# A change to a kernel

A Trainium2 kernel in raw Bass for eight cores. Each change is traced through the code before it is run; then its result is given, and at the end why.

## The inputs

From the reference program:

~~~python
D_MODEL = 1024
BATCH = 8
SEQ = 4096
DEPTH = 2
DEC_BATCH = 8
DEC_SEQ = 64
PAST_LEN = 1024
Q_BLOCK = 128
FOX_HEADS = 8
FOX_HEAD_DIM = 64
FOX_DIM = FOX_HEADS * FOX_HEAD_DIM
CONV_DIM = 512
CONV_WIDTH = 3
GMLP_CHUNK = 128
GMLP_GROUPS = 8
GMLP_DIM = D_MODEL
GMLP_GROUP_DIM = GMLP_DIM // GMLP_GROUPS
MEM_LEN = 256
MEM_HEADS = 4
MEM_HEAD_DIM = 128
MEM_DIM = MEM_HEADS * MEM_HEAD_DIM
D_FF = ((8 * D_MODEL + 3 * 256 - 1) // (3 * 256)) * 256
N_EVEN = (DEPTH + 1) // 2
N_ODD = DEPTH // 2
DEEPNORM_ALPHA = (2 * DEPTH) ** 0.25
DEEPNORM_BETA = (8 * DEPTH) ** -0.25
LN_EPS = 1e-5
EVEN_SPLITS = (FOX_DIM, 2 * FOX_DIM, 3 * FOX_DIM, 3 * FOX_DIM + FOX_HEADS,
               3 * FOX_DIM + FOX_HEADS + CONV_DIM, 3 * FOX_DIM + FOX_HEADS + 2 * CONV_DIM)
EVEN_IN_DIM = 3 * FOX_DIM + FOX_HEADS + 3 * CONV_DIM
def setup_inputs(seed: int = 0) -> dict:
    key = jax.random.key(seed)
    ks = iter(jax.random.split(key, 40))
    nrm = lambda shape, s=1.0: jax.random.normal(next(ks), shape, jnp.float32) * s
    d = D_MODEL
    return {
        'x_prompt': nrm((BATCH, SEQ, d)),
        'x_sample': nrm((DEC_BATCH, DEC_SEQ, d)),
        'cache_fox_k': nrm((N_EVEN, DEC_BATCH, PAST_LEN, FOX_HEADS, FOX_HEAD_DIM)),
        'cache_fox_v': nrm((N_EVEN, DEC_BATCH, PAST_LEN, FOX_HEADS, FOX_HEAD_DIM)),
        'cache_fox_logf': jax.nn.log_sigmoid(nrm((N_EVEN, DEC_BATCH, PAST_LEN, FOX_HEADS)) + 2.5),
        'state_conv': nrm((N_EVEN, DEC_BATCH, CONV_WIDTH - 1, CONV_DIM), 0.5),
        'cache_mem_k': nrm((DEPTH, DEC_BATCH, MEM_LEN, MEM_HEADS, MEM_HEAD_DIM)),
        'cache_mem_v': nrm((DEPTH, DEC_BATCH, MEM_LEN, MEM_HEADS, MEM_HEAD_DIM)),
        'mem_prompt': nrm((BATCH, MEM_LEN, d)),
        'w_in_even': nrm((N_EVEN, d, EVEN_IN_DIM), d ** -0.5),
        'b_forget': jax.random.uniform(next(ks), (N_EVEN, FOX_HEADS), jnp.float32, 1.0, 4.0),
        'conv_w': nrm((N_EVEN, CONV_WIDTH, CONV_DIM), CONV_WIDTH ** -0.5),
        'w_out_even': nrm((N_EVEN, FOX_DIM + CONV_DIM, d), (FOX_DIM + CONV_DIM) ** -0.5 * DEEPNORM_BETA),
        'w_in_odd': nrm((N_ODD, d, 2 * GMLP_DIM), d ** -0.5),
        'b_in_odd': nrm((N_ODD, 2 * GMLP_DIM), 0.02),
        'gmlp_norm_g': 1.0 + nrm((N_ODD, GMLP_DIM), 0.02),
        'gmlp_norm_b': nrm((N_ODD, GMLP_DIM), 0.02),
        'gmlp_w_s': nrm((N_ODD, GMLP_GROUPS, GMLP_CHUNK, GMLP_CHUNK), GMLP_CHUNK ** -0.5),
        'gmlp_b_s': 1.0 + nrm((N_ODD, GMLP_GROUPS, GMLP_CHUNK), 0.02),
        'w_out_odd': nrm((N_ODD, GMLP_DIM, d), GMLP_DIM ** -0.5 * DEEPNORM_BETA),
        'mem_w_q': nrm((DEPTH, d, MEM_DIM), d ** -0.5),
        'mem_w_k': nrm((DEPTH, d, MEM_DIM), d ** -0.5),
        'mem_w_v': nrm((DEPTH, d, MEM_DIM), d ** -0.5),
        'mem_w_o': nrm((DEPTH, MEM_DIM, d), MEM_DIM ** -0.5 * DEEPNORM_BETA),
        'ffn_w_gate': nrm((DEPTH, d, D_FF), d ** -0.5),
        'ffn_w_up': nrm((DEPTH, d, D_FF), d ** -0.5),
        'ffn_w_down': nrm((DEPTH, D_FF, d), D_FF ** -0.5 * DEEPNORM_BETA),
        'ln_g': 1.0 + nrm((DEPTH, 3, d), 0.02),
        'ln_b': nrm((DEPTH, 3, d), 0.02),
    }
~~~

## The kernel

This version passes the check below. Parts that the changes do not touch are left out, as marked.

~~~python
import contextlib
from dataclasses import dataclass
import numpy as np
import concourse.bass as bass
import concourse.mybir as mybir
from concourse.bass_utils import run_bass_kernel_spmd
F32 = mybir.dt.float32
BF16 = mybir.dt.bfloat16
AF = mybir.ActivationFunctionType
ALU = mybir.AluOpType
NTILE = 8
SMP = 8
ALPHA = float((2 * 2) ** 0.25)
EPS = 1e-5
MSC = float(128 ** -0.5)
TOK = 4160
WSPEC = {
    'win0': (1024, 3080), 'wout0': (1024, 1024), 'win1': (1024, 2048), 'wout1': (1024, 1024),
}
for _l in range(2):
    WSPEC[f'mq{_l}'] = (1024, 512); WSPEC[f'mk{_l}'] = (1024, 512); WSPEC[f'mv{_l}'] = (1024, 512)
    WSPEC[f'mo{_l}'] = (512, 1024)
    WSPEC[f'fg{_l}'] = (1024, 2816); WSPEC[f'fu{_l}'] = (1024, 2816); WSPEC[f'fd{_l}'] = (2816, 1024)
BIG = 210944
class Counts:
    def __init__(self, known):
        self.known = known
        self.at = {}
        self.n = {}
        self.bank = {}
    def mark(self, sem, key, by):
        self.n[sem] = self.n.get(sem, 0) + by
        self.at[sem, key] = self.n[sem]
        return by
class Lane:
    def __init__(self, e, name, sems, counts):
        self.e = e
        self.name = name
        self.sems = sems
        self.counts = counts
        self.seen = {}
    def wait_ge(self, sem, key):
        if not self.counts.known:
            return
        v = self.counts.known[sem, key]
        if v > self.seen.get(sem, 0):
            self.seen[sem] = v
            self.e.wait_ge(self.sems[sem], v)
    def done(self, key):
        return self.sems[self.name], self.counts.mark(self.name, key, 1)
    def landed(self, sem, key):
        return self.sems[sem], self.counts.mark(sem, key, 16)
# ... lines 53 to 62 left out
ORDER = [0, SMP, 1, 2, 3, 4, 5, 6, 7]
TAG = {t: ORDER.index(t) for t in ORDER}
def cols_of(t):
    return (4096, 64) if t == SMP else (t * 512, 512)
FFN_TILES = [(i * 384, 384) for i in range(10)] + [(3840, 320)]
XSEQ = [(t, s) for t in ORDER for s in range(1 if t == SMP else 4)]
XIDX = {k: i for i, k in enumerate(XSEQ)}
XSLOT = {k: i % 2 for i, k in enumerate(XSEQ)}
STGSEQ = [(p, t, s) for t in ORDER for p in ('kt', 'vt') for s in range(1 if t == SMP else 4)]
STGIDX = {k: i for i, k in enumerate(STGSEQ)}
PIECES = [(4096, 64, SMP)] + [(t * 512 + j * 256, 256, t) for t in range(NTILE) for j in range(2)]
def piece_stages(u):
    out = [(('lx', u), -0.60)]
    for m in range(4):
        out += [(('wo', u, m, q), 0.02 + 0.13 * m + 0.03 * q) for q in range(4)]
    out += [(('st', u, 0), 0.62), (('sub', u, 0, 0), 0.64), (('rs', u, 0), 0.66), (('sub', u, 0, 1), 0.66), (('mul', u, 0, 0), 0.72),
            (('mul', u, 0, 1), 0.75), (('aff', u, 0, 0), 0.78), (('xb', u, 0), 0.79), (('aff', u, 0, 1), 0.82), (('xb', u, 1), 0.83)]
    for m in range(2):
        out += [(('mq', u, m, q), 1.0 + 0.07 * m + 0.015 * q) for q in range(4)]
    for h in range(4):
        out += [(('sm', u, h), 1.17 + 0.12 * h), (('om', u, h), 1.23 + 0.12 * h)]
    for m in range(4):
        out += [(('mo', u, m, q), 1.67 + 0.05 * m + 0.02 * q) for q in range(2)]
    out += [(('st', u, 1), 1.92), (('sub', u, 1, 0), 1.94), (('rs', u, 1), 1.96), (('sub', u, 1, 1), 1.96), (('mul', u, 1, 0), 2.02),
            (('mul', u, 1, 1), 2.05), (('aff', u, 1, 0), 2.08), (('aff', u, 1, 1), 2.11), (('sp', u), 2.13)]
    return out
def attention_order():
    steps = [(t, c, b) for t in range(NTILE) for c in range(4) for b in range(4 * t + 4)]
    n = len(steps)
    turn = (n - 18) / 16.5
    begin = [18 + turn * u for u in range(15)] + [n, n + 0.62 * turn]
    for u, (_, _, t) in enumerate(PIECES):
        assert t == SMP or u >= 15 or begin[u] >= 8 * (t + 1) * (t + 2) + 7
    places = {}
    for u in range(len(PIECES)):
        for k, (stage, at) in enumerate(piece_stages(u)):
            places.setdefault(max(18 if u < 3 else 0, int(begin[u] + at * turn)), []).append((begin[u] + at * turn, u, k, stage))
    for u, (_, _, t) in enumerate(PIECES[1:15], 1):
        at = max(begin[u] - 0.5 * turn, 8 * (t + 1) * (t + 2) + 4)
        places.setdefault(int(at), []).append((at, u, 0, ('lc', u)))
    out = [('bias', 0), ('aug', 0, 0), ('aug', 0, 1), ('aug', 0, 2), ('aug', 0, 3)]
    out += [('qt', 0, c) for c in range(4)]
    for g, (t, c, b) in enumerate(steps):
        if b == 0 and c == 0 and t == 1:
            out += [('mem', 'T', 0)] + [('mem', p, l) for l in range(2) for p in ('k', 'v')] + [('mem', 's', 0)]
        if b == 0 and c == 1 and t + 1 < NTILE:
            out.append(('bias', t + 1))
        if b == 0 and c > 0 and t + 1 < NTILE:
            out += [('qt', t + 1, c - 1), ('aug', t + 1, c - 1)]
        if b == 0 and c == 0 and t > 0:
            out += [('qt', t, 3), ('aug', t, 3)]
        out.append(('S', g))
        out += [p[3] for p in sorted(places.pop(g, []))]
        if g >= 2:
            out.append(('PV', g - 2))
            if steps[g - 2][1] == 3 and steps[g - 2][2] == 4 * steps[g - 2][0] + 3:
                out.append(('cs', steps[g - 2][0]))
    out += [('PV', n - 2), ('PV', n - 1), ('cs', 7), ('lc', 15), ('lc', 16), ('free',)]
    for g in sorted(places):
        out += [p[3] for p in sorted(places[g])]
    return steps, out
STEPS, ATT = attention_order()
def ffn_order(l):
    out = []
    n = len(FFN_TILES)
    def norm_of(i):
        at = {3: [('st', i)], 4: [('sub', i, 0)], 5: [('rs', i), ('sub', i, 1)], 6: [('mul', i, 0)], 7: [('mul', i, 1)]}
        for c in range(8):
            at.setdefault(7 + c, []).append(('aff', i, c))
        if l == 0:
            at[15] = [('sp', i)]
        else:
            for s in range(3):
                at[16 + 2 * s] = [('y', i, s)]
        return at
    for i in range(n):
        out.append(('ld', i))
        at = norm_of(i - 1) if i > 0 else {}
        for f in range(22):
            out.append(('gu', i, f))
            out += at.get(f, [])
        if i == n - 1:
            out.append(('free',))
        for m in range(8):
            out.append(('dn', i, m))
    for f, stages in sorted(norm_of(n - 1).items()):
        out += stages
    return out
def gmlp_order():
# ... lines 152 to 154 left out
    for i in range(last + 1):
# ... lines 156 to 158 left out
        if t is None:
            out.append(('free', 1))
        else:
            out.append(('ld', t))
        for s in range(4):
            if s < nsub:
                out.append(('v', t, s))
            if q is not None:
                if s < 2:
                    out.append(('mul', q, 1, s))
                out += [('aff', q, 1, 2 * s), ('aff', q, 1, 2 * s + 1)]
        if q is not None:
            out.append(('sp', q))
        if t is not None:
            out.append(('lx', t))
        if p is not None:
            out.append(('st', p, 0))
        for c in range(8):
            if t is not None:
                out.append(('u', t, c))
            if c == 0 and t is not None:
                out.append(('vs', t))
            if c == 1:
                if p is not None:
                    out += [('sub', p, 0, 0), ('rs', p, 0), ('sub', p, 0, 1)]
                if t is not None:
                    out.append(('vr', t))
            if c == 3 and p is not None:
                out.append(('mul', p, 0, 0))
# ... lines 188 to 211 left out
GMLP = gmlp_order()
FFN = [ffn_order(0), ffn_order(1)]
def build_once(known):
    nc = bass.Bass("TRN2", target_bir_lowering=False)
    din = lambda name, shape: nc.dram_tensor(name, list(shape), F32, kind="ExternalInput").ap()
    dout = lambda name, shape: nc.dram_tensor(name, list(shape), F32, kind="ExternalOutput").ap()
# ... lines 218 to 232 left out
    hid = lambda name, shape, dt: nc.dram_tensor(name, list(shape), dt, kind="Internal").ap()
    XD = [hid(f'x_{k}', (128, 8, TOK), F32) for k in range(4)]
    QD = hid('q_d', (128, 4, 4096), BF16); CVD = hid('cv_d', (128, 4, 4096), BF16); ATD = hid('at_d', (128, 4, 4096), BF16)
    MKD = hid('mk_d', (128, 4, 256), BF16); MVD = hid('mv_d', (128, 2, 512), BF16)
    counts = Counts(known)
    es = contextlib.ExitStack()
    with es:
        sb = lambda name, shape, dt: es.enter_context(nc.sbuf_tensor(name, list(shape), dt))
# ... lines 241 to 244 left out
        PS = [es.enter_context(nc.psum_tensor(f'ps{i}', [128, 512], F32)) for i in range(8)]
        def view(off, shape, dt):
            n = int(np.prod(shape))
            a = big[:, off // 2: off // 2 + n] if dt == BF16 else big[:, off // 2: off // 2 + 2 * n].bitcast(F32)
            if len(shape) == 2:
                return a.rearrange("p (a b) -> p a b", a=shape[0])
            if len(shape) == 3:
                return a.rearrange("p (a b c) -> p a b c", a=shape[0], b=shape[1])
            return a
        KT = view(0, (4, 4096), BF16)
# ... lines 255 to 279 left out
        FR = [view(209152 + i * 64, (4, 4), F32) for i in range(2)]
# ... lines 281 to 291 left out
        catA = [view(147456 + i * 4096, (4, 512), BF16) for i in range(2)]
        Pb = [view(156032 + i * 2048, (2, 512), BF16) for i in range(4)]
        aug = view(164224, (4, 384), BF16)
        QT = view(167296, (4, 512), BF16)
        QM = view(171392, (4, 256), BF16); OM = view(173440, (4, 256), BF16)
        PM = [view(175488 + i * 1024, (2, 256), BF16) for i in range(2)]
        Nu = view(177536, (512,), F32); De = view(179584, (512,), F32); Rc = view(181632, (512,), F32); Rm0 = view(183680, (256,), F32)
# ... lines 299 to 303 left out
        HT = view(135168, (22, 384), BF16)
# ... lines 305 to 318 left out
        UT = view(108544, (8, 512), BF16); VN = view(116736, (4, 1024), BF16); GT = view(124928, (8, 512), BF16)
# ... lines 320 to 347 left out
        sems = {n: es.enter_context(nc.semaphore('s_' + n)) for n in names}
        block = es.enter_context(nc.Block())
        def tensor_program(pe):
# ... lines 351 to 353 left out
            def claim(b, key, *by):
                for who, k in freed.get(b, ()):
                    pe.wait_ge(who, k)
                freed[b] = by
                counts.bank[key] = b
                return PS[b]
            def rotate(banks, key, *by):
                i = turn.get(banks, 0)
                turn[banks] = i + 1
                return claim(banks[i % len(banks)], key, *by)
            def chain(out, ks, lhs, rhs, first, last):
                for kc in ks:
                    i = mm(out, lhsT=lhs(kc), rhs=rhs(kc), start=(kc == first), stop=(kc == last))
                return i
            def moments(ln, n, N, banks):
                pe.wait_ge('pool', ('sum', ln))
                b6 = rotate(banks, ('mean', ln), ('dve', ('mu', ln)))
                b7 = rotate(banks, ('msq', ln), ('dve', ('var', ln)))
                mm(b6[:, 0:n], lhsT=inv_b[:, :], rhs=N.sbf[:, 0:n], start=True, stop=True)
                mm(b7[:, 0:n], lhsT=inv_b[:, :], rhs=N.qbf[:, 0:n], start=True, stop=True).then_inc(*pe.done(('st', ln)))
            ALL = tuple(range(8))
            def xpose(i, subs):
                t = ORDER[i]
                sw = 64 if t == SMP else 128
                for s in subs:
                    slot = XSLOT[t, s]
                    pe.wait_ge(f'xi{slot}', ('x', t, s))
                    for half in range(2):
                        ps = rotate(ALL, ('xin', t, s, half), ('act', ('xin', t, s, half)))
                        for q in range(4):
                            c = half * 4 + q
                            last = tr(out=ps[:, q * 128:q * 128 + sw], in_=xin[slot][0:sw, c * 128:(c + 1) * 128], identity=ident[0:sw, 0:sw])
                        last.then_inc(*pe.done(('xin', t, s, half)))
# ... lines 387 to 477 left out
            SB = ((0, 1), (2, 3))
            FILL = (6, 7)
            TAIL = (6, 7, 0, 1, 2, 3)
            def fill_bank(u, part, key, *by):
                return rotate(TAIL, key, *by) if u >= 15 else claim(6 + part, key, *by)
            for it in ATT:
# ... lines 484 to 553 left out
                elif kind == 'sm':
                    _, u, h = it
                    _, n, t = PIECES[u]
                    K = memKTs0 if t == SMP else memKT0
# ... lines 558 to 560 left out
                    for mb in range(2):
                        last = mm(ps[:, mb * n:(mb + 1) * n], lhsT=K[:, h, mb * 128:(mb + 1) * 128], rhs=QM[:, h, 0:n], start=True, stop=True)
                    last.then_inc(*pe.done(('sm', u, h)))
                elif kind == 'om':
                    _, u, h = it
                    _, n, t = PIECES[u]
                    V = memVs0 if t == SMP else memV0
# ... lines 568 to 572 left out
                    for mb in range(2):
                        last = mm(ps[:, n:2 * n], lhsT=ones_b[:, :], rhs=PM[h % 2][:, mb, 0:n], start=(mb == 0), stop=(mb == 1))
                    last.then_inc(*pe.done(('om', u, h)))
                elif kind == 'mo':
                    _, u, m, q = it
                    n = PIECES[u][1]
                    if q == 0:
                        pe.wait_ge('wt4', ('mo0', 0))
                        pm_ = fill_bank(u, 1, ('proj', (u, 0, 1), m), ('dve', ('res', (u, 0, 1), m)))
                        pe.wait_ge('dve', ('om', u, 3))
                    ch = 2 * m + q
                    last = chain(pm_[:, q * n:(q + 1) * n], range(4), lambda kc: mo0[:, kc, ch * 128:(ch + 1) * 128], lambda kc: OM[:, kc, 0:n], 0, 3)
# ... lines 585 to 668 left out
            for it in GMLP:
# ... lines 670 to 721 left out
                elif kind == 'sm':
                    h = it[2]
                    K = memKTs1 if t == SMP else memKT1
# ... lines 725 to 729 left out
                elif kind == 'om':
                    h = it[2]
                    V = memVs1 if t == SMP else memV1
# ... lines 733 to 750 left out
        def scalar_program(act):
            bank = lambda key: PS[counts.bank[key]]
            run = act.e.activation
            def stage(key, n_rows):
                i = STGIDX[key]
                act.wait_ge('pe', key)
                if key[0] == 'vt':
                    act.wait_ge('dve', key)
                if i >= 4:
                    act.wait_ge(f'so{i % 4}', STGSEQ[i - 4])
                act.e.copy(out=stg[i % 4][0:n_rows, :], in_=bank(key)[0:n_rows, :]).then_inc(*act.done(key))
            def square(ln, m, n, x, N, prior):
                act.wait_ge('dve', ('res', ln, m))
                if m >= 2:
                    act.wait_ge('pool', ('qa', ln, max(1, m - 2)))
                elif prior is not None:
                    act.wait_ge('pool', ('sum', prior))
                run(out=N.sq[m % 2][:, 0:n], in_=x[:, m, 0:n], func=AF.Square).then_inc(*act.done(('sq', ln, m)))
            def deviation(ln, n, N):
                act.wait_ge('dve', ('var', ln))
                run(out=N.rstd[:, 0:n], in_=N.var[:, 0:n], func=AF.Ln, bias=EPS).then_inc(*act.done(('lnv', ln)))
                act.wait_ge('act', ('lnv', ln))
                run(out=N.rstd[:, 0:n], in_=N.rstd[:, 0:n], func=AF.Exp, scale=-0.5).then_inc(*act.done(('rstd', ln)))
            def affine(ln, n, x, l, k, c):
                act.wait_ge('dve', ('nrm', ln, c // 4))
                run(out=x[:, c, 0:n], in_=x[:, c, 0:n], func=AF.Identity, bias=lnb(l, k, c), scale=lng(l, k, c)).then_inc(*act.done(('aff', ln, c)))
            def evict_x(i, subs):
                t = ORDER[i]
                sw = 64 if t == SMP else 128
                for s in subs:
                    for half in range(2):
                        act.wait_ge('pe', ('xin', t, s, half))
                        if i > 0:
                            act.wait_ge('x0s', ORDER[i - 1])
                            act.wait_ge('dve', ('xb', ORDER[i - 1], 0 if ORDER[i - 1] == SMP else 3))
                        act.e.copy(out=xTa[:, half * 4:half * 4 + 4, s * 128:s * 128 + sw],
                                   in_=four(bank(('xin', t, s, half))[:, :])[:, :, 0:sw]).then_inc(*act.done(('xin', t, s, half)))
# ... lines 788 to 793 left out
            for i, t in enumerate(ORDER):
# ... lines 795 to 816 left out
                act.wait_ge('dve', ('f', t))
                run(out=lt, in_=lt, func=AF.Exp, scale=-1.0).then_inc(*act.done(('fe', t)))
                act.wait_ge('act', ('fe', t))
                run(out=lt, in_=lt, func=AF.Ln, bias=1.0).then_inc(*act.done(('fl', t)))
                for cc in range(4):
                    act.wait_ge('pe', ('h', t, cc))
# ... lines 823 to 828 left out
                    act.wait_ge('act', 'colsB')
                    run(out=ca[cc % 2][:, 0:n], in_=pre[cc % 2][:, 0:n], func=AF.Copy, scale=cwcol(0, cc)).then_inc(*act.done(('ca', t, cc)))
                if t == SMP:
                    for j in range(4):
# ... lines 833 to 835 left out
                    for h in range(8):
                        act.wait_ge('dve', ('sadd', h))
                        if h >= 2:
                            act.wait_ge('pe', ('so', h - 2))
                        run(out=sP[h % 2][:, 0:8, :], in_=sS[h % 2][:, 0:8, :], func=AF.Exp)
                        run(out=sP[h % 2][0:64, 8, :], in_=sS[h % 2][0:64, 8, :], func=AF.Exp).then_inc(*act.done(('sexp', h)))
            act.wait_ge('dve', ('bg', 7, 3))
            act.wait_ge('qd', 7)
# ... lines 844 to 847 left out
            def mem_out(key):
                j = outs[0]
                outs[0] += 1
                if j >= 4:
                    act.wait_ge(f'mo{j % 4}', j - 4)
                act.e.copy(out=mst_out[j % 4][:, :], in_=bank(key)[:, :]).then_inc(*act.done(key))
            for it in ATT:
                kind = it[0]
                if kind == 'bias' and it[1] > 0:
                    act.wait_ge('dve', ('frd', it[1]))
                    run(out=FR[it[1] % 2][:, :, :], in_=FR[it[1] % 2][:, :, :], func=AF.Exp).then_inc(*act.done(('fr', it[1])))
                elif kind == 'S':
                    g = it[1]
                    t, c, b = STEPS[g]
                    qlo = max(0, b - 4 * t) * 128
                    act.wait_ge('pe', ('s', g))
                    act.wait_ge('dve', ('bias', t))
                    if g >= 4:
                        act.wait_ge('pe', ('pv', g - 4))
                    for e_ in range(2):
                        h = 2 * c + e_
                        run(out=Pb[g % 4][:, e_, qlo:512], in_=bank(('s', g, e_))[:, qlo:512], func=AF.Exp, bias=biasb[t % 2][:, b, h:h + 1],
                            scale=0.125).then_inc(*act.done(('exp', g, e_)))
                elif kind == 'rs':
                    _, u, k = it
                    deviation((u, 0, k), PIECES[u][1], norm1)
                elif kind == 'sm':
                    _, u, h = it
                    n = PIECES[u][1]
                    act.wait_ge('pe', ('sm', u, h))
                    if h >= 2:
                        act.wait_ge('pe', ('om', u, h - 2))
                    run(out=PM[h % 2][:, :, 0:n], in_=two(bank(('sm', u, h)), n), func=AF.Exp, scale=MSC).then_inc(*act.done(('pm', u, h)))
                elif kind == 'mem' and it[1] == 'T':
                    for mb in range(2):
                        act.wait_ge('pe', ('memT', mb))
                        act.e.copy(out=memT[:, :, mb * 128:(mb + 1) * 128],
                                   in_=asb(bank(('memT', mb))[:, :]).rearrange("p (c x) -> p c x", c=8)).then_inc(*act.done(('memT', mb)))
                elif kind == 'mem' and it[1] == 's':
                    act.wait_ge('pe', ('kms', 0))
                    act.e.copy(out=memKTs0[:, :, :], in_=asb(bank(('kms', 0))[:, :]).rearrange("p (c x) -> p c x", c=4)).then_inc(*act.done(('kms', 0)))
                elif kind == 'mem':
                    _, part, l = it
                    if part == 'k':
                        K = memKT0 if l == 0 else memX[0]
# ... lines 893 to 900 left out
            def feed_forward(l):
                ysn = [0]
                for it in FFN[l]:
# ... lines 904 to 907 left out
                    if kind == 'gu':
                        f = it[2]
                        act.wait_ge('pe', ('g', l, i, f))
                        if f >= 2:
                            act.wait_ge('dve', ('ht', l, i, f - 2))
                        run(out=sg[f % 2][:, 0:n], in_=bank(('g', l, i, f))[:, 0:n], func=AF.Silu).then_inc(*act.done(('sg', l, i, f)))
                    elif kind == 'dn':
                        square(ln, it[2], n, x, norm2, (i - 1, 'f', l) if i > 0 else None)
# ... lines 916 to 936 left out
            def recip(t, h, n):
                r = Rm[h % 2][:, 0:n]
                act.wait_ge('pe', ('om1', t, h))
                if h >= 2:
                    act.wait_ge('dve', ('om1', t, h - 2))
                run(out=r, in_=bank(('dm1', t, h))[:, 0:n], func=AF.Ln).then_inc(*act.done(('dml', t, h)))
                act.wait_ge('act', ('dml', t, h))
                run(out=r, in_=r, func=AF.Exp, scale=-1.0).then_inc(*act.done(('rcm', t, h)))
            for it in GMLP:
                kind = it[0]
# ... lines 947 to 953 left out
                if kind == 'v':
                    s = it[2]
                    act.wait_ge('dve', ('vb', t, s, 1))
                    run(out=vst[s][0:sw, :], in_=vst[s][0:sw, :], func=AF.Gelu).then_inc(*act.done(('vg', t, s)))
                elif kind == 'vr':
                    act.wait_ge('dve', ('vm', t, nsub - 1))
                    run(out=rs4[0:sw, 0:nsub], in_=mvar[0:sw, 0:nsub, 1], func=AF.Ln, bias=EPS).then_inc(*act.done(('vln', t)))
                    act.wait_ge('act', ('vln', t))
                    run(out=rs4[0:sw, 0:nsub], in_=rs4[0:sw, 0:nsub], func=AF.Exp, scale=-0.5).then_inc(*act.done(('vrs', t)))
                elif kind == 'u':
                    c = it[2]
                    act.wait_ge('pe', ('u', t, c))
                    run(out=UT[:, c, 0:n], in_=bank(('u', t, c))[:, 0:n], func=AF.Gelu, bias=bincol(c)).then_inc(*act.done(('u', t, c)))
                elif kind in ('wo', 'mo'):
                    ln = (t, 1, 0 if kind == 'wo' else 1)
# ... lines 969 to 972 left out
                    elif prior[0] is not None:
                        act.wait_ge('pool', ('qa', prior[0], 3))
                    run(out=norm3.sq[m % 2][:, 0:n], in_=x[:, m, 0:n], func=AF.Square).then_inc(*act.done(('sq', ln, m)))
                    if m == 7:
                        prior[0] = ln
                elif kind == 'rs':
                    deviation((t, 1, it[2]), n, norm3)
                elif kind == 'xb':
                    c = it[2]
                    ln = (t, 1, 0)
                    act.wait_ge('dve', ('nrm', ln, c // 4))
                    run(out=xbm[:, c, 0:n], in_=x[:, c, 0:n], func=AF.Identity, bias=lnb(1, 0, c), scale=lng(1, 0, c)).then_inc(*act.done(('xb', ln, c)))
                elif kind == 'aff':
                    _, _, k, c = it
# ... lines 987 to 993 left out
                elif kind == 'sm':
                    h = it[2]
                    for mb in range(2):
                        act.wait_ge('pe', ('sm1', t, h, mb))
                        if h >= 2:
                            act.wait_ge('pe', ('om1', t, h - 2))
                        run(out=PM1[(h % 2) * 2 + mb][:, 0:n], in_=bank(('sm1', t, h, mb))[:, 0:n], func=AF.Exp, scale=MSC).then_inc(*act.done(('pm1', t, h, mb)))
                elif kind == 'om':
                    recip(t, it[2], n)
            feed_forward(1)
        def vector_program(dve):
# ... lines 1005 to 1007 left out
            def residual(ln, m, n, x):
                dve.wait_ge('pe', ('proj', ln, m))
                stt(out=x[:, m, 0:n], in0=x[:, m, 0:n], scalar=ALPHA, in1=bank(('proj', ln, m))[:, 0:n],
                    op0=ALU.mult, op1=ALU.add).then_inc(*dve.done(('res', ln, m)))
            def moments(ln, n, N):
                dve.wait_ge('pe', ('st', ln))
                copy(out=N.mu[:, 0:n], in_=bank(('mean', ln))[:, 0:n]).then_inc(*dve.done(('mu', ln)))
                dve.wait_ge('dve', ('mu', ln))
                tt(out=N.var[:, 0:n], in0=N.mu[:, 0:n], in1=N.mu[:, 0:n], op=ALU.mult).then_inc(*dve.done(('mm', ln)))
                dve.wait_ge('dve', ('mm', ln))
                tt(out=N.var[:, 0:n], in0=bank(('msq', ln))[:, 0:n], in1=N.var[:, 0:n], op=ALU.subtract).then_inc(*dve.done(('var', ln)))
            def center(ln, n, x, N, h):
                v = x[:, 4 * h:4 * h + 4, 0:n]
                tt(out=v, in0=v, in1=wide(N.mu, 4, n), op=ALU.subtract).then_inc(*dve.done(('sub', ln, h)))
            def scale_up(ln, n, x, N, h):
                v = x[:, 4 * h:4 * h + 4, 0:n]
                dve.wait_ge('act', ('rstd', ln))
                dve.wait_ge('dve', ('sub', ln, h))
                tt(out=v, in0=v, in1=wide(N.rstd, 4, n), op=ALU.mult).then_inc(*dve.done(('nrm', ln, h)))
            def normalize(ln, n, x, N):
                for h in range(2):
                    v = x[:, 4 * h:4 * h + 4, 0:n]
                    tt(out=v, in0=v, in1=wide(N.mu, 4, n), op=ALU.subtract).then_inc(*dve.done(('sub', ln, h)))
                dve.wait_ge('act', ('rstd', ln))
                for h in range(2):
                    v = x[:, 4 * h:4 * h + 4, 0:n]
                    dve.wait_ge('dve', ('sub', ln, h))
                    tt(out=v, in0=v, in1=wide(N.rstd, 4, n), op=ALU.mult).then_inc(*dve.done(('nrm', ln, h)))
            def cast_x(i, subs):
                t = ORDER[i]
                sw = 64 if t == SMP else 128
                for s in subs:
                    dve.wait_ge('act', ('xin', t, s, 1))
                    copy(out=xba[i % 2][:, :, s * 128:s * 128 + sw], in_=xTa[:, :, s * 128:s * 128 + sw]).then_inc(*dve.done(('xb', t, s)))
            cast_x(0, (0, 1, 2, 3))
            for i, t in enumerate(ORDER):
# ... lines 1044 to 1108 left out
                if t == SMP:
                    dve.wait_ge('dve', 'bias_s')
                    for h in range(9):
# ... lines 1112 to 1122 left out
                        if h > 0:
# ... lines 1124 to 1129 left out
                            if g > 0:
                                dve.wait_ge('dve', ('scat', g - 1))
                            dve.e.reciprocal(out=r, in_=ps[lo:lo + 64, 64:128]).then_inc(*dve.done(('srec', g)))
                            dve.wait_ge('dve', ('srec', g))
                            tt(out=catS[lo:lo + 64, c, :], in0=ps[lo:lo + 64, 0:64], in1=r, op=ALU.mult).then_inc(*dve.done(('scat', g)))
# ... lines 1135 to 1137 left out
            def mask(g):
                t, c, b = STEPS[g]
                if b >= 4 * t:
                    q0 = (b - 4 * t) * 128
                    p = Pb[g % 4][:, :, q0:q0 + 128]
                    dve.wait_ge('act', ('exp', g, 1))
                    tt(out=p, in0=p, in1=wide(mask_b, 2, 128), op=ALU.mult).then_inc(*dve.done(('mask', g)))
# ... lines 1145 to 1147 left out
            for it in ATT:
# ... lines 1149 to 1181 left out
                elif kind == 'PV':
                    g = it[1]
                    t, c, b = STEPS[g]
                    if g == len(STEPS) - 2:
                        mask(g + 1)
                    if b in (4 * t - 1, 4 * t + 3):
                        dve.wait_ge('pe', ('pv', g))
                    if b == 4 * t - 1:
                        dve.wait_ge('act', ('fr', t))
                        dve.wait_ge('dve', ('cat', t, c - 1) if c > 0 else ('cat', t - 1, 3))
                        f = FR[t % 2][:, :, c].unsqueeze(2).to_broadcast([128, 4, 128])
                        tt(out=four(Nu[:, :]), in0=four(bank(('o', t, c))[:, :]), in1=f, op=ALU.mult).then_inc(*dve.done(('evac', t, c, 'past')))
                        tt(out=four(De[:, :]), in0=four(bank(('den', t, c))[:, :]), in1=f, op=ALU.mult).then_inc(*dve.done(('rec', t, c, 'past')))
                    elif b == 4 * t + 3:
                        if (t, c) != (0, 0):
                            dve.wait_ge('dve', ('cat', t, c - 1) if c > 0 else ('cat', t - 1, 3))
                        if t >= 2:
                            dve.wait_ge('ats', t - 2)
                        if t == 0:
                            copy(out=De[:, :], in_=bank(('den', t, c))[:, :]).then_inc(*dve.done(('rec', t, c, 'now')))
                            copy(out=Nu[:, :], in_=bank(('o', t, c))[:, :]).then_inc(*dve.done(('evac', t, c, 'now')))
                        else:
                            dve.wait_ge('dve', ('rec', t, c, 'past'))
                            tt(out=De[:, :], in0=bank(('den', t, c))[:, :], in1=De[:, :], op=ALU.add).then_inc(*dve.done(('rec', t, c, 'now')))
                            tt(out=Nu[:, :], in0=bank(('o', t, c))[:, :], in1=Nu[:, :], op=ALU.add).then_inc(*dve.done(('evac', t, c, 'now')))
                        dve.wait_ge('dve', ('rec', t, c, 'now'))
                        dve.e.reciprocal(out=Rc[:, :], in_=De[:, :]).then_inc(*dve.done(('rcp', t, c)))
                        dve.wait_ge('dve', ('evac', t, c, 'now'))
                        dve.wait_ge('dve', ('rcp', t, c))
                        tt(out=catA[t % 2][:, c, :], in0=Nu[:, :], in1=Rc[:, :], op=ALU.mult).then_inc(*dve.done(('cat', t, c)))
                elif kind in ('wo', 'mo') and it[3] == (3 if kind == 'wo' else 1):
                    _, u, m, _ = it
                    n = PIECES[u][1]
                    ln = (u, 0, 0 if kind == 'wo' else 1)
                    x = xTp[u % 3][:, 2 * m:2 * m + 2, 0:n]
                    if kind == 'wo':
                        dve.wait_ge(f'xt{u % 3}', ('x', u))
                    else:
                        dve.wait_ge('dve', ('aff', (u, 0, 0), 7))
                        dve.wait_ge('pool', ('xb', (u, 0, 0), 1))
                    dve.wait_ge('pe', ('proj', ln, m))
                    stt(out=x, in0=x, scalar=ALPHA, in1=two(bank(('proj', ln, m)), n), op0=ALU.mult, op1=ALU.add).then_inc(*dve.done(('res', ln, m)))
                elif kind == 'st':
                    _, u, k = it
                    ln = (u, 0, k)
                    n = PIECES[u][1]
                    ps = bank(('mom', ln))
                    dve.wait_ge('pe', ('st', ln))
# ... lines 1230 to 1234 left out
                elif kind == 'sub':
                    _, u, k, h = it
                    center((u, 0, k), PIECES[u][1], xTp[u % 3], norm1, h)
                elif kind == 'mul':
                    _, u, k, h = it
                    scale_up((u, 0, k), PIECES[u][1], xTp[u % 3], norm1, h)
                elif kind == 'aff':
                    _, u, k, h = it
                    n = PIECES[u][1]
                    ln = (u, 0, k)
                    x = xTp[u % 3]
                    dve.wait_ge('dve', ('nrm', ln, h))
                    for c in range(4 * h, 4 * h + 4):
                        ts(out=x[:, c, 0:n], in0=x[:, c, 0:n], scalar1=lng(0, k, c), scalar2=lnb(0, k, c), op0=ALU.mult, op1=ALU.add).then_inc(*dve.done(('aff', ln, c)))
                elif kind == 'mq' and it[3] == 3:
                    _, u, m, _ = it
                    n = PIECES[u][1]
                    dve.wait_ge('pe', ('qm', u, m))
                    copy(out=QM[:, 2 * m:2 * m + 2, 0:n], in_=two(bank(('qm', u, m)), n)).then_inc(*dve.done(('qm', u, m)))
                elif kind == 'om':
                    _, u, h = it
                    n = PIECES[u][1]
                    ps = bank(('om', u, h))
                    dve.wait_ge('pe', ('om', u, h))
                    if h > 0:
                        dve.wait_ge('dve', ('om', u, h - 1))
                    dve.e.reciprocal(out=Rm0[:, 0:n], in_=ps[:, n:2 * n]).then_inc(*dve.done(('rcm', u, h)))
                    dve.wait_ge('dve', ('rcm', u, h))
                    tt(out=OM[:, h, 0:n], in0=ps[:, 0:n], in1=Rm0[:, 0:n], op=ALU.mult).then_inc(*dve.done(('om', u, h)))
                elif kind == 'mem' and it[1] == 'v':
                    l = it[2]
                    V = memV0 if l == 0 else memX[1]
                    for mb in range(2):
                        dve.wait_ge('pe', ('mv', l, mb))
                        copy(out=V[:, mb, :], in_=bank(('mv', l, mb))[:, :]).then_inc(*dve.done(('mv', l, mb)))
            def feed_forward(l):
                for it in FFN[l]:
                    kind, i = it[0], (it[1] if len(it) > 1 else 0)
                    c0, n = FFN_TILES[i]
                    ln = (i, 'f', l)
                    x = xTf[i % 2]
                    if kind == 'gu':
                        f = it[2]
# ... lines 1278 to 1299 left out
            def v_moments(t, s, sw):
                for half in range(2):
                    dve.wait_ge('act', ('vg', t, s))
                    last = dve.e.bn_stats(out=bns[0:sw, s, half, :], in_=vst[s][0:sw, half * 512:(half + 1) * 512])
                last.then_inc(*dve.done(('bn', t, s)))
                dve.wait_ge('dve', ('bn', t, s))
                dve.e.bn_aggr(out=mvar[0:sw, s, :], in_=bns[0:sw, s, :, :]).then_inc(*dve.done(('vm', t, s)))
            for it in GMLP:
                kind = it[0]
                if kind == 'free':
                    continue
                t = it[1]
# ... lines 1312 to 1367 left out
                elif kind == 'om':
                    h = it[2]
                    dve.wait_ge('pe', ('om1', t, h))
                    dve.wait_ge('act', ('rcm', t, h))
                    tt(out=OM1[:, h, 0:n], in0=bank(('om1', t, h))[:, 0:n], in1=Rm[h % 2][:, 0:n], op=ALU.mult).then_inc(*dve.done(('om1', t, h)))
            feed_forward(1)
        def pool_program(pool):
            e = pool.e
            tt = e.tensor_tensor
            def wload(i, key, dst, src):
                e.dma_start(out=dst, in_=src).then_inc(*pool.landed(f'wt{i}', key))
            W = {n: W32[n].rearrange("(kc p) m -> p kc m", p=128) for n in WSPEC}
# ... lines 1380 to 1443 left out
            for it in ATT:
# ... lines 1445 to 1482 left out
                elif kind == 'free':
                    pool.wait_ge('pe', ('pv', len(STEPS) - 1))
                    ffn_weights(pool, 0, 'g', range(5))
                    pool.wait_ge('ats', 7)
                    ffn_x(pool, 0, 0)
                    ffn_weights(pool, 0, 'u', range(5))
# ... lines 1489 to 1534 left out
        def ffn_weights(pool, l, part, blocks):
            src = {'g': f'fg{l}', 'u': f'fu{l}', 'd': f'fd{l}'}[part]
            dst, s0 = {'g': (fg, 0), 'u': (fu, 11), 'd': (fd, 22)}[part]
            w = W32[src].rearrange("(kc p) m -> p kc m", p=128)
            for j in blocks:
                pool.e.dma_start(out=dst[:, j, :, :], in_=w[:, :, j * 256:(j + 1) * 256]).then_inc(*pool.landed(f'wt{s0 + j}', ('ffn', l, part, j)))
        def ffn_x(pool, l, i):
            c0, n = FFN_TILES[i]
            if i >= 2:
                pool.wait_ge('pe', ('u', l, i - 2, 21))
            pool.e.dma_start(out=xbf[i % 2][:, :, 0:n], in_=XD[1 if l == 0 else 3][:, :, c0:c0 + n]).then_inc(*pool.landed(f'xb{i % 2}', ('ffn', l, i)))
        def gmlp_x(pool, t):
            c0, n = cols_of(t)
            i = TAG[t]
            if i >= 2:
                pool.wait_ge('pe', ('u', ORDER[i - 2], 7))
            need = min(10, (c0 + n - 1) // 384)
            for j in (need, need - 1):
                if j >= 0:
                    pool.wait_ge(f'xs{j % 2}', ('x2', j))
            pool.e.dma_start(out=xbg[i % 2][:, :, 0:n], in_=XD[2][:, :, c0:c0 + n]).then_inc(*pool.landed(f'xb{i % 2}', ('gmlp', t)))
        def gmlp_weights(pool):
            W = {n: W32[n].rearrange("(kc p) m -> p kc m", p=128) for n in ('win1', 'wout1', 'mq1', 'mo1')}
            pool.wait_ge('pe', ('u', 0, 10, 21))
            gmlp_x(pool, 0)
            for j in (4, 5, 6, 7, 0, 1, 2, 3):
                pool.e.dma_start(out=win1[:, :, j * 256:(j + 1) * 256], in_=W['win1'][:, :, j * 256:(j + 1) * 256]).then_inc(*pool.landed(f'wt{j}', ('win1', j)))
            pool.e.dma_start(out=wout1, in_=W['wout1']).then_inc(*pool.landed('wt8', ('wout1', 0)))
            pool.e.dma_start(out=mq1, in_=W['mq1']).then_inc(*pool.landed('wt9', ('mq1', 0)))
            pool.e.dma_start(out=mo1, in_=W['mo1']).then_inc(*pool.landed('wt10', ('mo1', 0)))
            pool.e.dma_start(out=kms1, in_=cmk[1].rearrange("(a p) d -> p a d", p=128)).then_inc(*pool.landed('kms1', 0))
            pool.e.dma_start(out=memVs1, in_=cmv[1].rearrange("(a p) d -> p a d", p=128)).then_inc(*pool.landed('mvs1', 0))
        def feed_sums(pool, l, add_up, at_free):
            prior = None
            for it in FFN[l]:
                if it[0] == 'ld' and it[1] + 1 < len(FFN_TILES):
                    ffn_x(pool, l, it[1] + 1)
                elif it[0] == 'dn':
                    _, i, m = it
                    ln = (i, 'f', l)
                    add_up(ln, m, FFN_TILES[i][1], xTf[i % 2], norm2, False, prior)
                    prior = ln if m == 7 else prior
                elif it[0] == 'free' and at_free is not None:
                    at_free(pool)
        def sync_program(sp):
            dma = sp.e.dma_start
            loaded = [0]
            def load_to(k):
                while loaded[0] <= min(k, len(XSEQ) - 1):
                    j = loaded[0]
                    loaded[0] += 1
                    t, s = XSEQ[j]
                    tok0, n = cols_of(t)
                    sw = 64 if t == SMP else 128
                    if j >= 2:
                        sp.wait_ge('pe', ('xin',) + XSEQ[j - 2] + (1,))
                    src = xs if t == SMP else xp[tok0 + s * 128:tok0 + s * 128 + sw, :]
                    dma(out=xin[j % 2][0:sw, :], in_=src).then_inc(*sp.landed(f'xi{j % 2}', ('x', t, s)))
            def spill_x0(i):
                t = ORDER[i]
                tok0, n = cols_of(t)
                sp.wait_ge('act', ('xin', t, 0 if t == SMP else 3, 1))
                dma(out=XD[0][:, :, tok0:tok0 + n], in_=xTa[:, :, 0:n]).then_inc(*sp.landed('x0s', t))
# ... lines 1598 to 1650 left out
            for it in ATT:
# ... lines 1652 to 1657 left out
                elif kind == 'cs':
                    t = it[1]
                    sp.wait_ge('dve', ('cat', t, 3))
                    dma(out=ATD[:, :, t * 512:(t + 1) * 512], in_=catA[t % 2][:, :, :]).then_inc(*sp.landed('ats', t))
                elif kind == 'lx':
                    u = it[1]
# ... lines 1664 to 1671 left out
                elif kind == 'lc':
# ... lines 1673 to 1676 left out
                    sp.wait_ge('pe', ('mv', 1, 1))
                    sp.wait_ge('ats', t)
                    dma(out=catL[u % 2][:, 0:4, 0:n], in_=ATD[:, :, c0:c0 + n]).then_inc(*sp.landed(f'cl{u % 2}', ('at', u)))
                    dma(out=catL[u % 2][:, 4:8, 0:n], in_=CVD[:, :, c0:c0 + n]).then_inc(*sp.landed(f'cl{u % 2}', ('cv', u)))
# ... lines 1681 to 1774 left out
        def _(e):
            tensor_program(Lane(e, 'pe', sems, counts))
        @block.scalar
        def _(e):
            scalar_program(Lane(e, 'act', sems, counts))
        @block.vector
        def _(e):
            vector_program(Lane(e, 'dve', sems, counts))
        @block.gpsimd
        def _(e):
            pool_program(Lane(e, 'pool', sems, counts))
        @block.sync
        def _(e):
            sync_program(Lane(e, 'sp', sems, counts))
    return nc, counts
def build_program():
    _, counted = build_once({})
    return build_once(counted.at)[0]
# ... lines 1793 to 1821 left out
_CACHE = {}
def kernel(**inputs):
# ... lines 1824 to 1829 left out
    R = res.results
# ... lines 1831 to 1847 left out
~~~

## The check

Each version is built for the chip and then run in the instruction-level simulator with its race detector on. The run must end, and the outputs must be finite and agree with the reference within bounds. A version can fail by a data race, a semaphore race, a deadlock, NaN or inf, wrong values, a read of memory that it has not written, or a refusal by the build. The simulator fills memory that was never written with NaN and refuses most reads of bytes that still belong to an earlier tile.

## Change 1, to the kernel above

~~~diff
--- before.py
+++ after.py
@@ -80,7 +80,7 @@
     for m in range(2):
         out += [(('mq', u, m, q), 1.0 + 0.07 * m + 0.015 * q) for q in range(4)]
     for h in range(4):
-        out += [(('sm', u, h), 1.17 + 0.12 * h), (('om', u, h), 1.23 + 0.12 * h)]
+        out += [(('sm', u, h), 1.17 + 0.12 * h), (('om', u, h), 1.23 + 0.12 * h), (('or', u, h), 1.25 + 0.12 * h)]
     for m in range(4):
         out += [(('mo', u, m, q), 1.67 + 0.05 * m + 0.02 * q) for q in range(2)]
     out += [(('st', u, 1), 1.92), (('sub', u, 1, 0), 1.94), (('rs', u, 1), 1.96), (('sub', u, 1, 1), 1.96), (('mul', u, 1, 0), 2.02),
@@ -115,9 +115,11 @@
         out += [p[3] for p in sorted(places.pop(g, []))]
         if g >= 2:
             out.append(('PV', g - 2))
-            if steps[g - 2][1] == 3 and steps[g - 2][2] == 4 * steps[g - 2][0] + 3:
-                out.append(('cs', steps[g - 2][0]))
-    out += [('PV', n - 2), ('PV', n - 1), ('cs', 7), ('lc', 15), ('lc', 16), ('free',)]
+        if g >= 4 and steps[g - 4][2] == 4 * steps[g - 4][0] + 3:
+            out.append(('rc',) + steps[g - 4][0:2])
+            if steps[g - 4][1] == 3:
+                out.append(('cs', steps[g - 4][0]))
+    out += [('PV', n - 2), ('PV', n - 1), ('rc', 7, 3), ('cs', 7), ('lc', 15), ('lc', 16), ('free',)]
     for g in sorted(places):
         out += [p[3] for p in sorted(places[g])]
     return steps, out
@@ -868,6 +870,23 @@
                         h = 2 * c + e_
                         run(out=Pb[g % 4][:, e_, qlo:512], in_=bank(('s', g, e_))[:, qlo:512], func=AF.Exp, bias=biasb[t % 2][:, b, h:h + 1],
                             scale=0.125).then_inc(*act.done(('exp', g, e_)))
+                elif kind == 'rc':
+                    _, t, c = it
+                    act.wait_ge('dve', ('rec', t, c, 'now'))
+                    if (t, c) != (0, 0):
+                        act.wait_ge('dve', ('cat', t, c - 1) if c > 0 else ('cat', t - 1, 3))
+                    run(out=Rc[:, :], in_=De[:, :], func=AF.Ln).then_inc(*act.done(('rcl', t, c)))
+                    act.wait_ge('act', ('rcl', t, c))
+                    run(out=Rc[:, :], in_=Rc[:, :], func=AF.Exp, scale=-1.0).then_inc(*act.done(('rcp', t, c)))
+                elif kind == 'or':
+                    _, u, h = it
+                    n = PIECES[u][1]
+                    act.wait_ge('pe', ('om', u, h))
+                    if (u, h) != (0, 0):
+                        act.wait_ge('dve', ('om', u, h - 1) if h > 0 else ('om', u - 1, 3))
+                    run(out=Rm0[:, 0:n], in_=bank(('om', u, h))[:, n:2 * n], func=AF.Ln).then_inc(*act.done(('rml', u, h)))
+                    act.wait_ge('act', ('rml', u, h))
+                    run(out=Rm0[:, 0:n], in_=Rm0[:, 0:n], func=AF.Exp, scale=-1.0).then_inc(*act.done(('rco', u, h)))
                 elif kind == 'rs':
                     _, u, k = it
                     deviation((u, 0, k), PIECES[u][1], norm1)
@@ -1195,8 +1214,6 @@
                     elif b == 4 * t + 3:
                         if (t, c) != (0, 0):
                             dve.wait_ge('dve', ('cat', t, c - 1) if c > 0 else ('cat', t - 1, 3))
-                        if t >= 2:
-                            dve.wait_ge('ats', t - 2)
                         if t == 0:
                             copy(out=De[:, :], in_=bank(('den', t, c))[:, :]).then_inc(*dve.done(('rec', t, c, 'now')))
                             copy(out=Nu[:, :], in_=bank(('o', t, c))[:, :]).then_inc(*dve.done(('evac', t, c, 'now')))
@@ -1204,11 +1221,13 @@
                             dve.wait_ge('dve', ('rec', t, c, 'past'))
                             tt(out=De[:, :], in0=bank(('den', t, c))[:, :], in1=De[:, :], op=ALU.add).then_inc(*dve.done(('rec', t, c, 'now')))
                             tt(out=Nu[:, :], in0=bank(('o', t, c))[:, :], in1=Nu[:, :], op=ALU.add).then_inc(*dve.done(('evac', t, c, 'now')))
-                        dve.wait_ge('dve', ('rec', t, c, 'now'))
-                        dve.e.reciprocal(out=Rc[:, :], in_=De[:, :]).then_inc(*dve.done(('rcp', t, c)))
-                        dve.wait_ge('dve', ('evac', t, c, 'now'))
-                        dve.wait_ge('dve', ('rcp', t, c))
-                        tt(out=catA[t % 2][:, c, :], in0=Nu[:, :], in1=Rc[:, :], op=ALU.mult).then_inc(*dve.done(('cat', t, c)))
+                elif kind == 'rc':
+                    _, t, c = it
+                    if t >= 2:
+                        dve.wait_ge('ats', t - 2)
+                    dve.wait_ge('dve', ('evac', t, c, 'now'))
+                    dve.wait_ge('act', ('rcp', t, c))
+                    tt(out=catA[t % 2][:, c, :], in0=Nu[:, :], in1=Rc[:, :], op=ALU.mult).then_inc(*dve.done(('cat', t, c)))
                 elif kind in ('wo', 'mo') and it[3] == (3 if kind == 'wo' else 1):
                     _, u, m, _ = it
                     n = PIECES[u][1]
@@ -1251,15 +1270,12 @@
                     n = PIECES[u][1]
                     dve.wait_ge('pe', ('qm', u, m))
                     copy(out=QM[:, 2 * m:2 * m + 2, 0:n], in_=two(bank(('qm', u, m)), n)).then_inc(*dve.done(('qm', u, m)))
-                elif kind == 'om':
+                elif kind == 'or':
                     _, u, h = it
                     n = PIECES[u][1]
                     ps = bank(('om', u, h))
                     dve.wait_ge('pe', ('om', u, h))
-                    if h > 0:
-                        dve.wait_ge('dve', ('om', u, h - 1))
-                    dve.e.reciprocal(out=Rm0[:, 0:n], in_=ps[:, n:2 * n]).then_inc(*dve.done(('rcm', u, h)))
-                    dve.wait_ge('dve', ('rcm', u, h))
+                    dve.wait_ge('act', ('rco', u, h))
                     tt(out=OM[:, h, 0:n], in0=ps[:, 0:n], in1=Rm0[:, 0:n], op=ALU.mult).then_inc(*dve.done(('om', u, h)))
                 elif kind == 'mem' and it[1] == 'v':
                     l = it[2]
~~~

### Trace

1. The hunks in order.
   - `piece_stages` gains `('or', u, h)` at 1.25 + 0.12h, between `om` and the next `sm`.
   - `attention_order` gains `('rc', t, c)` four loop trips after the last block of a head pair, moves `cs` behind it, and adds `('rc', 7, 3)` to the tail.
   - `scalar_program` gains `rc` (De to Rc by Ln, then Exp with scale -1) and `or` (the `om` bank columns n:2n to Rm0, likewise). New act keys are `rcl`, `rcp`, `rml` and `rco`.
   - The vector program drops `wait_ge('ats', t - 2)` and the tail of the `now` branch.
   - A vector `rc` branch takes over that wait and the catA product.
   - The vector `om` branch becomes `or`, without its reciprocal.

2. Is each head pair given one `rc`, and early enough? There are 4·(4+8+…+32) = 576 steps.
   - First: (0,0) ends at step 3, its `PV` item is in trip 5, and `rc` is at the end of trip 7.
   - Next: (0,1) runs steps 4 to 7, and its `now` work is at `PV` 7 in trip 9. That work waits for `cat` (0,0), which stands in trip 7.
   - Middle: a later pair starting at step s has its `past` work at step s+3, in trip s+5. The previous pair's last step is s-1, so its `rc` is in trip s+3.
   - Last: step 575 would need trip 579, which the loop does not reach, and the explicit `('rc', 7, 3)` supplies it after `('PV', n - 1)`. No other pair ends in steps 572 to 575. Every pair is covered once.

3. Does `cs` still precede the `lc` that waits for it? Tile t's last step is 8(t+1)(t+2)-1, so `cs` is now at the end of trip 8(t+1)(t+2)+3. The placement `max(begin[u] - 0.5 * turn, 8 * (t + 1) * (t + 2) + 4)` puts `lc` in the following trip at the earliest. The sync queue therefore meets `cs` first. The explicit `lc` 15 and 16 follow `('cs', 7)`.

4. De now crosses from vector to scalar. Ln waits `('rec', t, c, 'now')`, so it sees the finished sum. Can the vector engine overwrite De under Ln? The next write, `past` or `now`, first waits `cat` of the previous pair. That `cat` waits `wait_ge('act', ('rcp', t, c))`, and Exp waits `('rcl', t, c)`, so Ln has completed. Nu is rewritten behind the same `cat` wait, and its reader `cat` waits `('evac', t, c, 'now')`. Both directions are closed.

5. Rc is written by scalar and read by vector. The overwrite is guarded by `act.wait_ge('dve', ('cat', t, c - 1) if c > 0 else ('cat', t - 1, 3))`. `Lane.wait_ge` may omit it because `rec` of (t,c) carries a higher dve count, but reaching that count itself implies the earlier `cat`, since the `rec` work waited for it. Exp in place waits `rcl`, which matters because instruction order on one engine alone is not data visibility.

6. Are Rc's bytes free at the first scalar write? Rc spans 181632 to 183680 of the shared area. The first Ln waits a vector `rec` (0,0), so it inherits whatever the vector engine had waited for before its former reciprocal. It also reads De only after a `copy` has written all 512 columns.

7. Rm0, 1024 bytes at 183680, is the weaker-looking case: the first scalar `or` waits only `('pe', ('om', 0, 0))`. Could an earlier-phase vector access still be outstanding? The `om` matmul needs PM, which needs `sm`, which reads QM written by the vector `mq` copies. The printed `sm` matmul reads `QM[:, h, 0:n]`, though its wait lines (558 to 560) are left out. Given that data dependency in the passing version, the vector engine's earlier-phase work stands before those copies. The later guards are printed: `('om', u, h - 1)` or `('om', u - 1, 3)`. In the tail, piece 16 starts 0.62 turn after piece 15; its first `or` falls at 1.87 on piece 15's scale, after 15's last at 1.61, so the u order of the guard matches the order of use.

8. PSUM: the scalar engine now reads the `om` bank, and the Trainium skill's PSUM page says any two engines on one bank and quadrant at once collide, reads with reads included. Scalar waits `pe` `om`; vector waits `('rco', u, h)` before `in0=ps[:, 0:n]`. Ln is the only scalar access and precedes `rco`. The two never overlap. The claim for that bank is in lines 568 to 572, left out; a release at vector `('om', u, h)` comes after both reads, since `om` follows `rco`.

9. Does moving the vector `om` product to `or` let the tensor queue ask for a bank too early? `or` h is at 1.25 + 0.12h and the next `sm` at 1.29 + 0.12h; `or` 3 is at 1.61 and `mo` at 1.67, where `pe.wait_ge('dve', ('om', u, 3))` stands. The following piece overlaps by one turn: its `wo` claims with q = 0 fall at 1.02, 1.15, 1.28 and 1.41, outside the windows 1.23–1.25, 1.35–1.37, 1.47–1.49 and 1.59–1.61. Its `st` is at 1.62, after 1.61. In the tail six banks rotate, so a bank returns only after six claims. No claim waits on a later item.

10. A cycle across engines? Vector `rc` waits scalar `rcp` of the same item; scalar `rc` waits vector work of an earlier `PV` item. Vector `or` waits scalar `rco` of the same item; scalar `or` waits tensor `om` and vector `om` of earlier items. Each wait points backward in the common list or along one same-item chain, so the list orders them.

11. The moved `ats` wait: catA[t % 2] is written only in vector `rc`, where `wait_ge('ats', t - 2)` now precedes the product. For t = 2, c = 0 it waits the store of tile 0, issued at an earlier `cs`. Covered. `cs` waits `('cat', t, 3)`, whose dve count includes c = 0 to 2.

12. The pool `free` item starts `fg` loads after the last `pv` and the rest after `ats` 7. `ats` 7 follows `cat` (7,3), hence the last Rc access. The `fg` loads were already unordered with the vector normalisation of (7,3), which touched the same De, Nu and Rc bytes, so no byte gains a new overlap.

13. Operands and values: scalar may read fp32 PSUM and SBUF, and Ln and Exp with scale -1.0 need no new tensor. Denominators are sums of exponentials, so Ln takes a positive input; Exp of its negative is the reciprocal. The Trainium skill's ScalarE page records table errors of about 165 ULP for exp, far below bf16 rounding of catA and OM. Old dve keys `rcp` and `rcm` have no printed reader left; a hidden one would be a lookup failure, but the printed consumers wait `cat` and `om`. Queues already ignore kinds they lack, as with `rs` and `sub`.

14. No fault was followed to a failure. The riskiest new access is the scalar read of the `om` bank into Rm0; the wait `dve.wait_ge('act', ('rco', u, h))` and the guard on `('om', u, h - 1)` or `('om', u - 1, 3)` close it. The forecast is a pass, with the left-out claim lines as the remaining doubt.

Verdict before the run: it passes the check (chance of passing: 88 in 100).

### Result

The version passed the check. It also gave the right result on a Trainium2 chip.

## Why change 1 passed

A near version deadlocked:

~~~text
DeadlockException: Deadlock detected!
simulate(): machine quiescent with 5 timeline(s) still parked — deadlock:
  Core 0: DVE waits for ACT, ACT waits for PE, PE waits for DVE.
  Core 0: DVE is stuck at I-36320 (EventSemaphore, just before kernel.py:1279): s_act (Sem101) is 471 and must be >= 2314. ACT I-29362 (Activation, kernel.py:899) would add 1, but comes 1 instruction after I-29361, where ACT is stuck; 2994 more instructions would add to it.
[cut]
~~~

From that version to this one:

~~~diff
--- before.py
+++ after.py
@@ -887,5 +887,5 @@
                     run(out=Rm0[:, 0:n], in_=bank(('om', u, h))[:, n:2 * n], func=AF.Ln).then_inc(*act.done(('rml', u, h)))
                     act.wait_ge('act', ('rml', u, h))
-                    run(out=Rm0[:, 0:n], in_=Rm0[:, 0:n], func=AF.Exp, scale=-1.0).then_inc(*act.done(('rcm', u, h)))
+                    run(out=Rm0[:, 0:n], in_=Rm0[:, 0:n], func=AF.Exp, scale=-1.0).then_inc(*act.done(('rco', u, h)))
                 elif kind == 'rs':
                     _, u, k = it
@@ -1276,5 +1276,5 @@
                     ps = bank(('om', u, h))
                     dve.wait_ge('pe', ('om', u, h))
-                    dve.wait_ge('act', ('rcm', u, h))
+                    dve.wait_ge('act', ('rco', u, h))
                     tt(out=OM[:, h, 0:n], in0=ps[:, 0:n], in1=Rm0[:, 0:n], op=ALU.mult).then_inc(*dve.done(('om', u, h)))
                 elif kind == 'mem' and it[1] == 'v':
~~~

The fragile point is the name of the key that `or` publishes. `Counts.mark` stores `self.at[sem, key] = self.n[sem]`, so a second use of one key on one semaphore overwrites the first count, and the second build waits for the later one.

In the kernel before the change, `('rcm', u, h)` was counted on `dve`, while `recip` counts `('rcm', t, h)` on `act`. The semaphore name in the key kept them apart. Change 1 moves the attention reciprocal to `act`, where `t` runs 0 to 8, `u` 0 to 16 and `h` 0 to 3 in both. The line that keeps it right is `.then_inc(*act.done(('rco', u, h)))` with `dve.wait_ge('act', ('rco', u, h))`.

The near version differs only in `'rcm'` there. Its message has DVE needing `s_act` at 2314 while it stands at 471: a count from the much later GMLP phase, likely for `('rcm', 0, 0)`; the message does not name the key. DVE then cannot produce `om`, PE waits for DVE, ACT for PE.

The rule comes from the code. This version passed the simulator and the chip; the near version on a chip: not run.

The trace in hindsight. The forecast was right. Steps 4, 5, 8 and 10 decided it, closing the crossings of De, Rc and the `om` bank by printed waits. None tested whether the new act keys were unique; step 13 looked only at the removed dve keys, so the real risk went unseen.

Step 2 is false: "has its `past` work at step s+3, in trip s+5". The branch is `b == 4 * t - 1`, so it is step s+4t-1, trip s+4t+1; s+3 holds for t = 1 only. The previous `rc`, in trip s+3, still comes first.

Steps 7, 8 and 9 rested on left-out claim or wait lines, and step 12 on weight placements not printed. The pass settles those doubts for this schedule only.

To carry over. When a change moves a producer to another engine in a kernel whose waits look counts up by semaphore and key, check that no other producer on that engine marks the same key, other phases included: here the last mark wins, and an early wait becomes a wait for a later phase.
